# A change to a kernel

A Trainium2 kernel in raw Bass. Each change is traced through the code before it is run; then its result is given, and at the end why.

## The inputs

From the reference program:

~~~python
D_MODEL = 1024
BATCH = 1
SEQ = 256
DEPTH = 1
A_HEADS = 8
A_HEAD_DIM = 64
A_WIDTH = A_HEADS * A_HEAD_DIM
MOBA_BLOCK = 256
MOBA_TOPK = 3
MOBA_Q_CHUNK = 32
REL_BUCKETS = 32
REL_MAX_DIST = 128
B_HEADS = 8
B_HEAD_DIM = 64
B_WIDTH = B_HEADS * B_HEAD_DIM
DECAY_LORA = 64
AAA_LORA = 64
GATE_LORA = 160
GN_EPS = 64e-5
COL_A = 3 * A_WIDTH
COL_B = 3 * B_WIDTH + DECAY_LORA + AAA_LORA + GATE_LORA
COL_G = 2 * D_MODEL
TOTAL_IN = COL_A + COL_B + COL_G
PEER_HEADS = 8
PEER_NKEYS = 128
PEER_EXPERTS = PEER_NKEYS * PEER_NKEYS
PEER_TOPK = 16
PEER_QDIM = 256
PEER_HALF = PEER_QDIM // 2
PEER_CHUNK = 128
RMS_EPS = 1e-6
NEG = -1e30
kernel_name = 'moba_rwkv7_peer_hybrid'
_drawn_inputs = setup_inputs
def setup_inputs(seed: int = 0) -> dict:
    key = jax.random.key(seed)
    ks = jax.random.split(key, 26)
    f32 = jnp.float32
    L = DEPTH
    def nrm(k, shape, scale):
        return jax.random.normal(k, shape, f32) * scale
    ratio = jnp.arange(B_WIDTH, dtype=f32) / (B_WIDTH - 1)
    return {
        'x': nrm(ks[0], (BATCH, SEQ, D_MODEL), 1.0),
        'norm1_g': 1.0 + nrm(ks[1], (L, D_MODEL), 0.02),
        'w_in': nrm(ks[2], (L, D_MODEL, TOTAL_IN), D_MODEL ** -0.5),
        'rwkv_mu': jax.random.uniform(ks[3], (L, COL_B), f32),
        'w0': (-6.5 + 5.0 * ratio ** 0.85)[None, :] + nrm(ks[4], (L, B_WIDTH), 0.1),
        'w_lora_up': nrm(ks[5], (L, DECAY_LORA, B_WIDTH), 0.1),
        'a0': nrm(ks[6], (L, B_WIDTH), 0.1),
        'a_lora_up': nrm(ks[7], (L, AAA_LORA, B_WIDTH), AAA_LORA ** -0.5),
        'g_lora_up': nrm(ks[8], (L, GATE_LORA, B_WIDTH), GATE_LORA ** -0.5),
        'k_k': 0.85 + nrm(ks[9], (L, B_WIDTH), 0.05),
        'k_a': 1.0 + nrm(ks[10], (L, B_WIDTH), 0.05),
        'r_k': nrm(ks[11], (L, B_HEADS, B_HEAD_DIM), 0.1),
        'lnx_g': 1.0 + nrm(ks[12], (L, B_WIDTH), 0.02),
        'lnx_b': nrm(ks[13], (L, B_WIDTH), 0.02),
        'w_proj_a': nrm(ks[14], (L, A_WIDTH, D_MODEL), A_WIDTH ** -0.5),
        'w_proj_b': nrm(ks[15], (L, B_WIDTH, D_MODEL), B_WIDTH ** -0.5),
        'w_out': nrm(ks[16], (L, D_MODEL, D_MODEL), D_MODEL ** -0.5),
        'norm2_g': 1.0 + nrm(ks[17], (L, D_MODEL), 0.02),
        'peer_wq': nrm(ks[18], (L, D_MODEL, PEER_HEADS * PEER_QDIM), D_MODEL ** -0.5),
        'peer_subkeys': nrm(ks[19], (L, PEER_HEADS, 2, PEER_NKEYS, PEER_HALF), PEER_HALF ** -0.5),
        'peer_u': nrm(ks[20], (L, PEER_EXPERTS, D_MODEL), D_MODEL ** -0.5),
        'peer_v': nrm(ks[21], (L, PEER_EXPERTS, D_MODEL), 0.5),
        'rel_bias': nrm(ks[22], (A_HEADS, REL_BUCKETS), 0.5),
        'normf_g': 1.0 + nrm(ks[23], (D_MODEL,), 0.02),
    }
def setup_inputs(seed=0):
    import zlib
    import numpy as np
    out = dict(_drawn_inputs(seed))
    spreads = {}
    factors = {'lnx_g': 2.976, 'lnx_b': 2.873, 'normf_g': 2.902}
    for name, (base, spread) in spreads.items():
        noise = np.random.default_rng([zlib.crc32(name.encode()), seed]).standard_normal(out[name].shape)
        drawn = base * np.exp(spread * noise) if base else spread * noise
        out[name] = jnp.asarray(drawn.astype(out[name].dtype))
    for name, factor in factors.items():
        out[name] = (out[name] * factor).astype(out[name].dtype)
    return out
~~~

## The kernel

This version passes the check below. Parts that the changes do not touch are left out, as marked.

~~~python
import math
from contextlib import ExitStack
import concourse.bass as bass
from concourse import mybir
F32 = mybir.dt.float32
F32R = mybir.dt.float32r
F16 = mybir.dt.float16
U32 = mybir.dt.uint32
ALU = mybir.AluOpType
ACT = mybir.ActivationFunctionType
AX_X = mybir.AxisListType.X
P = 128
# ... lines 13 to 15 left out
KT = D // P
HEADS = 8
HD = 64
W = HEADS * HD
# ... lines 20 to 29 left out
LO_FIRST = 1
WIDE = list(range(18, 26))
PLAIN_UNITS = 6
NKEYS = 128
TOPK = 16
LO_QUERY = 3
# ... lines 36 to 45 left out
GATED_UNITS = NKEYS - FIRST
REPEATS = [P // tokens for tokens in GROUPS]
GATHERS = sum(GROUPS)
COLUMNS = [slice(0, GROUPS[0]), slice(GROUPS[0], GATHERS)]
PICKS_IN = 16 * (2 * sum(REPEATS) - 2)
# ... lines 51 to 63 left out
def block_program(nc, x_t, w_in, w_proj, w_out, w_q, u_t, u_rows, v_t, vecs, gain_row, lora_wa, lora_g, rel_bias_t, bucket_onehot,
                  consts, subkeys_t, out):
    with ExitStack() as ctx:
# ... lines 67 to 115 left out
        bias_dram = nc.dram_tensor("bias_rows", [HEADS, 512], F32, kind="Internal").ap()
# ... lines 117 to 156 left out
        Sb = area(0, 3072, HEADS, 384)
        vtokA = area(5120, 1024, NT, W)
        PT2 = area(7168, 1024, HEADS, P)
        PT01 = hot[:].rearrange("p a b c d -> p (a b c d)").rearrange("p (h k) -> p h k", h=HEADS)
# ... lines 161 to 205 left out
        cand = area(28160, HEADS * PAIRS, HEADS, PAIRS)
        bp = area(28160 + HEADS * PAIRS, P).bitcast(U32)
        bpf = area(28160 + HEADS * PAIRS + P, P)
# ... lines 209 to 238 left out
        lo_dve = sem("lo_made_by_vector")
        lo_pool = sem("lo_made_by_gpsimd")
# ... lines 241 to 294 left out
        staged_made, picks_in = sem("gathered_picks_staged"), sem("picks_and_rows_repeated")
# ... lines 296 to 303 left out
        U_OUT = U_PROJ + KT
        U_Q = U_OUT + KT
        U_U = U_Q + 2 * HEADS
        U_V = U_U + NKEYS
        def unit_bank(g):
            if g in MIX_AT:
                return MIX_AT.index(g) % 3
# ... lines 311 to 313 left out
        def value_slot(j):
            return lo[:, (U_V + j) % 4, :] if j < RAW else lo_pairs[j // 2 - 2][:, j % 2, :]
        def value_raw(j):
            return raw[:, (U_V + j) % 4, :] if j < RAW else raw_pairs[j // 2 - 2][:, j % 2, :]
# ... lines 318 to 325 left out
        def value_landing(j):
            w = (U_V + j) % 4
            return (landed[w], len(range(w, U_V, 4))) if j < RAW else (more_landed[j - RAW], 0)
        block = ctx.enter_context(nc.Block())
        @block.sync
        def _(sp):
# ... lines 332 to 342 left out
            sp.dma_start(con[:, C_M4:NCONST], consts[:, C_M4:NCONST]).then_inc(mask_in, 16)
            for g in range(RAW, U_PROJ):
                sp.wait_ge(unit_done, g - 3)
                load(w_in[g], g % 4)
                if g == BIAS_OUT:
                    sp.wait_ge(rows_sb, 1)
                    sp.dma_start(bias_dram, rowsb[0:HEADS, :]).then_inc(rows_out, 16)
                q = g - BIAS_IN
                if q == 0:
                    sp.wait_ge(rows_out, 16)
                if 0 <= q < 4:
                    h0, qt = 4 * (q // 2), q % 2
                    src = bass.AP(bias_dram.tensor, 512 * h0 + T - P - qt * P, [[1, P], [512, 4], [1, P + P * qt]])
                    sp.dma_start(Sb[:, h0:h0 + 4, P * qt:P * qt + P + P * qt], src).then_inc(bias_in, 16)
            for g in range(U_PROJ, U_OUT):
                sp.wait_ge(unit_done, g - 3)
                load(w_proj[g - U_PROJ], g % 4)
            for g in range(U_OUT, U_Q):
                sp.wait_ge(unit_done, g - 3)
                load(w_out[g - U_OUT], g % 4)
            for g in range(U_Q, U_U):
                sp.wait_ge(unit_done, g - 3)
                load(w_q[g - U_Q], g % 4)
                if g == U_Q + 3:
                    sp.wait_ge(h_made, 8)
                    sp.dma_start(subk, subkeys_t).then_inc(subk_in, 16)
            def load_expert(i, j):
                sp.wait_ge(unit_done, 4 * i + (U_U + j - 3))
                load(u_t[4 * i + j], (U_U + j) % 4)
            copies = [(n, times, q) for n, times in enumerate(REPEATS) for q in range(times)]
            def rows_repeated(n, times, q):
                tokens = GROUPS[n]
                sp.dma_start(repeated[n][tokens * q:tokens * q + tokens], repeated[n][0:tokens]).then_inc(picks_in, 16)
            def picks_spread(n, times, q):
                tokens, at = GROUPS[n], (P - TG, P - GROUPS[1])[n]
                sp.dma_start(picks[tokens * q:tokens * q + tokens, :, COLUMNS[n]],
                             staged[at:at + tokens, :, tokens * q:tokens * q + tokens]).then_inc(picks_in, 16)
            with sp.Fori(0, 2) as i:
                for j in range(RAW):
                    load_expert(i, j)
            sp.wait_ge(xrep_sb, 4)
            for m, copy in enumerate(copies):
                load_expert(2 + m // 4, m % 4)
                if copy[2]:
                    rows_repeated(*copy)
            with sp.Fori(2 + len(copies) // 4, SPREAD_AT) as i:
                for j in range(RAW):
                    load_expert(i, j)
            sp.wait_ge(staged_made, 2)
            sp.wait_ge(picks_ps, 3)
            for m, copy in enumerate(copies):
                load_expert(SPREAD_AT + m // 4, m % 4)
                picks_spread(*copy)
            with sp.Fori(SPREAD_AT + len(copies) // 4, NKEYS // 4) as i:
                for j in range(RAW):
                    load_expert(i, j)
            def load_value(u, j):
                sp.dma_start(value_raw(j), v_t[u]).then_inc(value_landing(j)[0], 16)
            for j in range(RAW):
                sp.wait_ge(unit_done, U_V + j - 3)
                load_value(j, j)
            sp.wait_ge(coef_made, GATED_UNITS + 2)
            for j in range(RAW, 2 * RAW):
                load_value(j, j)
            sp.dma_start(gain_all, gain_row.to_broadcast([P, D])).then_inc(gain_in, 16)
            with sp.Fori(1, NKEYS // 8) as i:
                for j in range(2 * RAW):
                    sp.wait_ge(unit_done, 8 * i + (U_V + j - 7))
                    load_value(8 * i + j, j)
            for tile in range(NT):
                sp.wait_ge(fin_sb, tile + 1)
                sp.dma_start(out_tiles[tile, :, 512:D], result[:, tile, 512:D]).then_inc(stored, 16)
            sp.wait_ge(stored, 64)
        @block.tensor
        def _(pe):
# ... lines 418 to 424 stand in the diff
                pe.wait_ge(lo_sem, lo_count)
            def product(ps, s, mh, ml, k0=0, k1=KT, tile_ready=None):
                for k in range(k0, k1):
                    if tile_ready:
                        tile_ready(k)
                    c = slice(P * k, P * k + P)
                    mm(ps, hi[:, s, c], mh[:, k, :], start=(k == k0), stop=False)
                    mm(ps, hi[:, s, c], ml[:, k, :], start=False, stop=False)
                    last = mm(ps, lo[:, s, c], mh[:, k, :], start=False, stop=(k == k1 - 1))
                return last
            def wide_product(bank, s, both, low_ready, tile_ready=None):
                for k in range(KT):
                    if tile_ready:
                        tile_ready(k)
                    mm(PS[:, bank, :], hi[:, s, P * k:P * k + P], both[:, k].rearrange("p s t -> p (s t)"), start=(k == 0),
                       stop=False, skip_group_check=True)
                pe.wait_ge(lo_pool, low_ready)
                for k in range(KT):
                    last = mm(PS[:, bank, 0:T], lo[:, s, P * k:P * k + P], both[:, k, 0, :], start=False, stop=(k == KT - 1),
                              skip_group_check=True)
                return last
            def spread_rms(bank):
                pe.wait_ge(root_made, 1)
                for t in range(NT):
                    last = mm(PS[:, bank, P * t:P * t + P], rms[:, t:t + 1].to_broadcast([P, P]), ident, start=True,
                              stop=True)
                last.then_inc(rms_ps, 1)
            def low_part_made(n):
                def wait(k):
                    if n == 0:
                        pe.wait_ge(xl_dve, k + 1)
                    elif k < XL_POOL:
                        pe.wait_ge(xl_pool, k + 1)
                    else:
                        pe.wait_ge(xl_dve, KT + k - XL_POOL + 1)
                return wait
            pe.sem_inc(act_evac, 2)
            pe.sem_inc(hot_ps, 2)
            pe.wait_ge(ones_made, 2)
            for _ in range(16):
                mm(PS[:, 3, 0:224], warm[:, 0:P], warm[:, 0:224], start=True, stop=True)
            for q in range(4):
                pe.wait_ge(sq_dve, q + 1)
                for k in (2 * q, 2 * q + 1):
                    last = mm(PS[:, 7, 0:T], ones, sq[:, k, :], start=(k == 0), stop=(k == KT - 1))
            last.then_inc(ss_ps, 1)
            def low_last(g):
                pe.wait_ge(hi_made, g + 1)
                for k in range(KT):
                    c = slice(P * k, P * k + P)
                    if g == 0:
                        pe.wait_ge(uh_made, k + 1)
                        pe.wait_ge(ul_made, k + 1)
                    mm(PS[:, g, 0:T], hi[:, g, c], uh[:, k, :], start=(k == 0), stop=False)
                    mm(PS[:, g, 0:T], hi[:, g, c], ul[:, k, :], start=False, stop=False)
                if g == 0:
                    pe.wait_ge(lo_dve, 1)
                else:
                    pe.wait_ge(lo_pool, g + 1 - LO_FIRST)
                for k in range(KT):
                    last = mm(PS[:, g, 0:T], lo[:, g, P * k:P * k + P], uh[:, k, :], start=False, stop=(k == KT - 1))
                last.then_inc(unit_done, 1)
            low_last(0)
            low_last(1)
            low_last(2)
            def in_unit(g, tile_ready=None):
                pe.wait_ge(hi_made, g + 1)
                if g not in WIDE:
                    pe.wait_ge(lo_pool, g + 1 - LO_FIRST)
                before = [p for p in range(g) if unit_bank(p) == unit_bank(g) and p not in range(26, 30)]
                if before and before[-1] in WIDE:
                    pe.wait_ge(halves_in, WIDE.index(before[-1]) + 1)
                elif before and before[-1] in MIX_AT:
                    pe.wait_ge(mix_made, MIX_AT.index(before[-1]) + 1)
                elif before:
# ... lines 500 to 502 left out
                if g in WIDE:
                    wide_product(unit_bank(g), g % 4, xb, g + 1 - LO_FIRST).then_inc(unit_done, 1)
# ... lines 505 to 575 left out
            def value_unit(g):
                splits_ready(g, lo_pool, g + 1 - LO_FIRST)
# ... lines 578 to 589 left out
            for h in range(HEADS):
# ... lines 591 to 646 left out
            pe.wait_ge(sc_sb, HEADS)
# ... lines 648 to 704 left out
            pe.wait_ge(pt_sb, 2 * HEADS)
# ... lines 706 to 724 left out
            for h in range(HEADS):
# ... lines 726 to 737 left out
            for g in range(U_PROJ, U_OUT):
                k = g - U_PROJ
                splits_ready(g, lo_pool, g + 1 - LO_FIRST)
# ... lines 741 to 746 left out
            for g in range(U_OUT, U_Q):
                k = g - U_OUT
                splits_ready(g, lo_pool, g + 1 - LO_FIRST)
# ... lines 750 to 755 left out
            def query_unit(i, j, tile_ready=None, first=False):
                pe.wait_ge(hi_made, 4 * i + (U_Q + j + 1))
                w, both_out = (U_Q + j) % 4, PS[:, j, :].rearrange("p (s t) -> p s t", s=2)
# ... lines 759 to 762 left out
                if first and j == 0:
                    pe.wait_ge(lo_dve, LO_FIRST + 1)
                elif first:
                    pe.wait_ge(lo_pool, U_Q - LO_FIRST + j)
                else:
                    pe.wait_ge(lo_dve, 4 * i + (U_Q + j + 1 + LO_DVE_Q))
# ... lines 769 to 789 left out
            with pe.Fori(2, 4) as i:
# ... lines 791 to 804 left out
            def expert_unit(i, j, tile_ready=None):
                pe.wait_ge(hi_made, 4 * i + (U_U + j + 1))
                w, o = (U_U + j) % 4, PS[:, U_BANKS[j], :]
# ... lines 808 to 812 left out
                pe.wait_ge(lo_pool, 4 * i + (LO_POOL_IN + j + 1))
# ... lines 814 to 836 left out
            evacs += U_U - U_Q
# ... lines 838 to 843 left out
            with pe.Fori(1, PICKS_AT + 1) as i:
# ... lines 845 to 852 left out
            with pe.Fori(PICKS_AT + 1, FIRST // 4) as i:
# ... lines 854 to 860 left out
            with pe.Fori(FIRST // 4 + 1, NKEYS // 4 - 2) as i:
# ... lines 862 to 864 left out
            for j in range(4):
                pe.wait_ge(coef_made, GATED_UNITS - 8 + j - 3 + 2)
                if GATED_UNITS - 8 + j < SECOND:
                    gated_unit(NKEYS // 4 - 2, j)
                else:
                    expert_unit(NKEYS // 4 - 2, j)
            for j in range(4):
                pe.wait_ge(coef_made, GATED_UNITS - 4 + j - 3 + 2)
                expert_unit(NKEYS // 4 - 1, j)
            def wide_value(j, c, start=False, u=8):
                return mm(PS[:, V_BANKS[c], 0:2 * TD].rearrange("p (s t) -> p s t", s=2),
                          hi[:, (U_V + j) % 4, P * c:P * c + P], coef_slot(u + j)[:, :, 0:TD], start=start, stop=False,
# ... lines 877 to 880 left out
            def value_ready(i, j):
                pe.wait_ge(hi_made, 8 * i + (U_V + j + 1))
                pe.wait_ge(gh_made, 8 * i + (j + 1))
                pe.wait_ge(gl_made, 8 * i + (j + 1))
            def whole_unit(i, j):
# ... lines 886 to 888 left out
                pe.wait_ge(lo_dve, 8 * i + (U_V + j + 1 + LO_DVE_V))
# ... lines 890 to 893 left out
            for c in range(KT - 1):
                if V_BANKS[c] in U_BANKS:
                    pe.wait_ge(coef_made, GATED_UNITS - 1 + U_BANKS.index(V_BANKS[c]))
                wide_value(0, c, start=True, u=0)
            pe.wait_ge(lo_pool, LO_POOL_V + 1)
# ... lines 899 to 906 left out
            pe.wait_ge(lo_pool, LO_POOL_V + 2)
# ... lines 908 to 912 left out
            with pe.Fori(1, NKEYS // 8 - 1) as i:
                for j in range(8):
                    whole_unit(i, j)
            final = NKEYS // 8 - 1
# ... lines 917 to 924 left out
            for c in range(KT):
# ... lines 926 to 929 left out
                if c == 0:
                    pe.wait_ge(lo_dve, 8 * final + (U_V + 7 + 1 + LO_DVE_V))
# ... lines 932 to 944 left out
        def _(act):
# ... lines 946 to 995 left out
            def gate_evac(*gs):
                for g in gs:
                    nc.scalar.activation(gate(GATE_AT.index(g)), finished(g), ACT.Sigmoid).then_inc(act_evac, 1)
            def gate_copy(*gs):
                for g in gs:
                    nc.scalar.copy(gate(GATE_AT.index(g)), finished(g)).then_inc(act_evac, 1)
# ... lines 1002 to 1012 left out
            nc.scalar.copy(rowsb[0:HEADS, :], PS[0:HEADS, 3, :]).then_inc(rows_sb, 1)
# ... lines 1014 to 1160 left out
            for g in range(U_OUT, U_Q):
# ... lines 1162 to 1167 left out
            def query_evac(i, j, cast=True):
                if cast:
                    hi_ahead(U_Q, i, j)
                act.wait_ge(unit_done, 4 * i + (U_Q + j + 1))
                nc.scalar.copy(qT[:, 4 * i + j, :], PS[:, j, T:2 * T]).then_inc(act_evac, 1)
            hi_ahead(U_Q, 0, 0)
# ... lines 1174 to 1182 left out
            with act.Fori(2, 4) as i:
# ... lines 1184 to 1193 left out
            def right_copy(i, j):
                act.wait_ge(unit_done, 4 * i + (U_U + j + 1))
# ... lines 1196 to 1200 left out
            for j in range(4):
                hi_ahead(U_U, 0, j)
# ... lines 1203 to 1210 left out
            with act.Fori(1, PICKS_AT) as i:
                for j in range(4):
                    hi_ahead(U_U, i, j)
                    right_copy(i, j)
                    first_half_gelu(i, j - 2)
            hi_ahead(U_U, PICKS_AT, 0)
            right_copy(PICKS_AT, 0)
            first_half_gelu(PICKS_AT, -2)
            hi_ahead(U_U, PICKS_AT, 1)
# ... lines 1220 to 1224 left out
            for j in (2, 3):
                hi_ahead(U_U, PICKS_AT, j)
                right_copy(PICKS_AT, j)
                first_half_gelu(PICKS_AT, j - 2)
            with act.Fori(PICKS_AT + 1, FIRST // 4) as i:
                for j in range(4):
                    hi_ahead(U_U, i, j)
# ... lines 1232 to 1242 left out
            def value_hi(i, j):
                arrival, before = value_landing(j % 8)
                act.wait_ge(arrival, 16 * (i + j // 8) + 16 * before + 16)
                nc.scalar.copy(hi[:, (U_V + j) % 4, :], value_raw(j % 8)).then_inc(hi_made, 1)
            def second_right_copy(i, j, last=False):
                if last and j >= 2:
                    value_hi(0, j - 2)
                else:
                    hi_ahead(U_U + FIRST, i, j)
                act.wait_ge(unit_done, 4 * i + (U_U + FIRST + j + 1))
# ... lines 1253 to 1265 left out
            with act.Fori(1, final - 2) as i:
# ... lines 1267 to 1276 left out
            def make_gh(i, j):
                act.wait_ge(unit_done, 4 * i + (U_V + j - 3))
# ... lines 1279 to 1290 left out
            act.wait_ge(unit_done, U_V)
# ... lines 1292 to 1296 left out
            with act.Fori(1, 3) as i:
# ... lines 1298 to 1301 left out
            with act.Fori(3, DOTS_DONE) as i:
                for j in range(8):
                    value_ahead(i, j)
            for j in range(4):
                value_ahead(DOTS_DONE, j)
            act.wait_ge(rows_used, LAST_DOT + 1)
            nc.scalar.activation(pick_dot[:, late_dots], pick_dot[:, late_dots], ACT.Gelu).then_inc(dots_gelu, 1)
            for j in range(4, 8):
                value_ahead(DOTS_DONE, j)
            with act.Fori(DOTS_DONE + 1, NKEYS // 8 - 1) as i:
                for j in range(8):
                    value_ahead(i, j)
            for j in range(6):
                value_ahead(NKEYS // 8 - 1, j)
            nc.scalar.preload_act_table(ACT.Sqrt)
            def squares(h, n):
                act.wait_ge(fin_ps, 4 * h + 4)
                b = 2 * h + n
                nc.scalar.activation(sq.rearrange("p a b -> p (a b)")[:, 512 * b:512 * b + 512], PS[:, OUT_AT[h][n], :],
                                     ACT.Square, accum_out=rms[:, b:b + 1]).then_inc(fin_sq, 1)
            def first_columns(n):
                act.wait_ge(fin_inv, n + 1)
                root = rms[:, 2 + n:3 + n]
                nc.scalar.activation(root, root, ACT.Sqrt).then_inc(fin_root, 1)
                act.wait_ge(fin_root, n + 1)
                act.wait_ge(gained, n + 1)
                nc.scalar.activation(result[:, n, 0:512], PS[:, OUT_AT[0][n], :], ACT.Copy, scale=root).then_inc(fin_act, 1)
            for h in range(2):
                for n in range(NT):
                    squares(h, n)
            for n in range(NT):
                first_columns(n)
                act.wait_ge(fin_act, n + 1)
                nc.scalar.dma_start(out_tiles[n, :, 0:512], result[:, n, 0:512]).then_inc(stored, 16)
        @block.gpsimd
        def _(pool):
            def make_lo(base, i, j):
                pool.wait_ge(hi_made, 4 * i + (base + j + 1))
                w = (base + j) % 4
                nc.gpsimd.tensor_tensor(lo[:, w, :], raw[:, w, :], hi[:, w, :].bitcast(F32),
                                        ALU.subtract).then_inc(lo_pool, 1)
            def operand_low():
                for k in range(XL_POOL):
                    pool.wait_ge(xh_made, KT + k + 1)
                    nc.gpsimd.tensor_tensor(xl[:, k, :], xn[:, k, :], xh[:, k, :].bitcast(F32),
                                            ALU.subtract).then_inc(xl_pool, 1)
            pool.wait_ge(lo_dve, 1)
            for g in range(1, 33):
                make_lo(g, 0, 0)
            for lv, size in enumerate(LEVELS):
                for q in range(4):
                    s = 4 * lv + q
                    if lv:
                        pool.wait_ge(x_sb, s - 3)
                    else:
                        pool.wait_ge(xt_dve, 1)
                    old, new = WT[:, pairs(q), :], VT[(lv + 1) % 2][:, pairs(q), :]
                    if size >= HD // 2:
                        pool.wait_ge(kept, columns_kept(s) - (2 if size < HD else 1))
                    if size == HD:
                        nc.gpsimd.tensor_copy(VA[half_rows(1), pairs(q), :], VT[1][half_rows(1), pairs(q), :]).then_inc(kept, 1)
                    elif size == HD // 2:
                        nc.gpsimd.tensor_copy(half_block(new, 0, 1), half_block(old, 0, 1)).then_inc(kept, 1)
                        pool.wait_ge(kept, columns_kept(s) - 1)
                        nc.gpsimd.tensor_copy(half_block(new, 1, 1), half_block(old, 1, 1)).then_inc(kept, 1)
                    else:
                        nc.gpsimd.tensor_copy(crossing(new, size), crossing(old, size)).then_inc(kept, 1)
            pool.wait_ge(kept, columns_kept(STEPS - 1))
            for g in range(33, U_Q):
                make_lo(g, 0, 0)
            for j in range(1, 1 + LO_QUERY):
                make_lo(U_Q, 0, j)
            operand_low()
            def gather(g):
                dots, n = ROW_WORK[g]
                rows = u_rows if dots else v_t.rearrange("n p d -> (n p) d")
# ... lines 1378 to 1389 stand in the diff
                        pool.wait_ge(rows_used, g + 1 - SLOTS)
                    gather(g)
            make_lo(U_V, 0, 0)
            make_lo(U_V, 0, 1)
            for g in range(len(GATHER_AT), 2 * GATHERS):
                pool.wait_ge(rows_used, g + 1 - SLOTS)
                gather(g)
        @block.vector
        def _(dve):
            steps = [0]
            def link(ins):
                steps[0] += 1
                ins.then_inc(dve_step, 1)
                dve.wait_ge(dve_step, steps[0])
            V = nc.vector
            def make_lo(base, i, j):
                w = (base + j) % 4
                dve.wait_ge(hi_made, 4 * i + (base + j + 1))
                V.tensor_tensor(lo[:, w, :], raw[:, w, :], hi[:, w, :].bitcast(F32),
                                ALU.subtract).then_inc(lo_dve, 1)
            def per_channel(a):
                return vec[:, a:a + 1]
            def rms_inverse(dst, src, inv):
                link(V.tensor_scalar(dst, src, 1.0 / D, RMS_EPS, ALU.mult, ALU.add))
                V.reciprocal(dst, dst).then_inc(inv, 1)
            def rms_scale(n, gain, bank, k0=0, k1=KT):
                if n:
                    dve.wait_ge(rms_ps, 1)
                for k in range(k0, k1):
                    V.scalar_tensor_tensor(out=normed(n, k), in0=xT[:, k, :], scalar=per_channel(gain + k),
                                           in1=PS[:, bank, 0:T], op0=ALU.mult, op1=ALU.mult).then_inc(scaled, 1)
            def operand_low(n, k0, k1):
                for k in range(k0, k1):
                    dve.wait_ge(xh_made, KT * n + (k if n else k | 1) + 1)
                    V.tensor_tensor(xl[:, k, :], normed(n, k), xh[:, k, :].bitcast(F32),
                                    ALU.subtract).then_inc(xl_dve, 1)
            V.memset(warm[:].bitcast(F32), 1.0).then_inc(ones_made, 1)
            V.memset(ones, 1.0).then_inc(ones_made, 1)
            V.memset(lg1, 0.0).then_inc(dve_step, 1)
            V.memset(relb[0:64, :], NEG).then_inc(dve_step, 1)
            steps[0] += 2
            V.memset(gn_eps, GN_EPS).then_inc(eps_made, 1)
            V.memset(rms_eps, RMS_EPS).then_inc(eps_made, 1)
            def unit_halves(*gs):
                for g in gs:
                    if g < U_QKV + CT:
                        v, right = query_reversed(qA[:, g - U_QKV, :]), PS[:, unit_bank(g), T:2 * T]
                        right = right.rearrange("p (n t) -> p n t", t=P)
                    else:
                        v, right = kA[:, g - U_QKV - CT, :], PS[:, unit_bank(g), T:2 * T]
                    dve.wait_ge(act_evac, copied(g))
                    V.tensor_tensor(v, right, v, ALU.add).then_inc(halves_in, 1)
            def expert_halves(i, j):
                dve.wait_ge(right_u, 4 * i + (j + 1))
                left = PS[:, U_BANKS[j], 0:TD]
                V.tensor_tensor(left, left, coef[:, 4 * i + j, :], ALU.add).then_inc(halves_u, 1)
            summed, columns_done = [0], [0]
            def ranked(columns):
                columns_done[0] += columns + RANK_FIXED
# ... lines 1449 to 1454 stand in the diff
                x2 = xT[:, 2 * q:2 * q + 2, :]
                V.tensor_tensor(sq[:, 2 * q:2 * q + 2, :], x2, x2, ALU.mult).then_inc(sq_dve, 1)
            def split_low(*ks):
                for k in ks:
                    dve.wait_ge(uh_made, k + 1)
                    V.scalar_tensor_tensor(out=ul[:, k, :], in0=xT[:, k, :], scalar=per_channel(V_N1 + k),
                                           in1=uh[:, k, :].bitcast(F32), op0=ALU.mult, op1=ALU.subtract).then_inc(ul_made, 1)
            square_x(0)
            square_x(1)
            split_low(0, 1)
            square_x(2)
            square_x(3)
            split_low(2, 3, 4, 5, 6, 7)
            make_lo(0, 0, 0)
            dve.wait_ge(x_root, 1)
            V.reciprocal(x_rms, x_root_sb).then_inc(x_rms_made, 1)
            dve.wait_ge(vec_in, 16)
            V.tensor_scalar(vec[:, V_KEEP:V_KEEP + NMIX], vec[:, V_MU:V_MU + NMIX], -1.0, 1.0, ALU.mult,
                            ALU.add).then_inc(keep_made, 1)
            def rescale(g):
                dve.wait_ge(unit_done, g + 1)
                V.tensor_tensor(PS[:, unit_bank(g), 0:T], PS[:, unit_bank(g), 0:T], x_rms, ALU.mult).then_inc(unit_scaled, 1)
            def mix_in(*gs):
                for g in gs:
                    if MIX_AT[g] < PLAIN_UNITS:
                        dve.wait_ge(unit_scaled, g + 1)
                    dve.wait_ge(mix_half, g + 1)
                    V.scalar_tensor_tensor(out=mix[g][:, 1:T], in0=PS[:, unit_bank(MIX_AT[g]), 0:T - 1], scalar=per_channel(V_MU + g),
                                           in1=mix[g][:, 1:T], op0=ALU.mult, op1=ALU.add).then_inc(mix_made, 1)
            dve.wait_ge(x_rms_made, 1)
            rescale(0)
            dve.wait_ge(x_inv_made, 1)
            rms_scale(0, V_N1, 7, 0, 2)
            mix_in(0)
            rms_scale(0, V_N1, 7, 2, 4)
            rescale(1)
            operand_low(0, 0, 2)
            mix_in(1)
            rescale(2)
            rms_scale(0, V_N1, 7, 4, 6)
            operand_low(0, 2, 4)
            mix_in(2)
            dve.wait_ge(xl_dve, 2)
            rms_scale(0, V_N1, 7, 6, 8)
            operand_low(0, 4, 6)
            rescale(3)
            operand_low(0, 6, 8)
            V.memset(Lz[:, :, 0:1], 0.0)
            mix_in(3)
            rescale(4)
            mix_in(4)
            rescale(5)
            dve.wait_ge(lor_sb, 2)
            link(V.memset(scan_ones, 1.0))
            def scan(*cs):
                for c in cs:
                    dve.wait_ge(lor_sb, 4 * (c // 2) + c % 2 + 1)
                    last = V.tensor_tensor_scan(Lz[:, c, 1:T + 1], scan_ones, lw[:, c, :], 0.0, ALU.mult, ALU.add)
                return last
            decay = math.exp(-0.5)
            scan(0, 1)
            link(scan(2, 3))
            mix_in(5, 6)
            link(V.tensor_copy(mids, Lz[:, :, 0:T + 1:HD]))
            V.tensor_tensor(fall_0, mids[:, :, 1:4:2], Lz[:, :, 0:P + 1:P], ALU.subtract)
            V.tensor_scalar(small[:, 32:40].rearrange("p (c n) -> p c n", n=2), mids[:, :, 1:4:2], decay, None, ALU.mult)
            V.tensor_scalar(small[:, 40:48].rearrange("p (c n) -> p c n", n=2), mids[:, :, 1:4:2], -decay, None, ALU.mult)
            V.tensor_tensor(small[:, 52:56].unsqueeze(2), mids[:, :, 1:2], Lz[:, :, HD + P:HD + P + 1], ALU.subtract
                            ).then_inc(mid_made, 1)
            dve.wait_ge(lor_sb, 2 * CT)
            for c in range(CT):
                last = V.tensor_scalar(k2[:, c, :], aB[:, c, :], 1.0, per_channel(V_KA + c), ALU.subtract, ALU.mult)
            link(last)
            roots = PS[:, KK_BANKS[0]:KK_BANKS[1] + 1, :].rearrange("p b (c t) -> p (b c) t", c=2)
            dve.wait_ge(kk_root, 2)
# ... lines 1530 to 1597 left out
            for h in range(HEADS):
# ... lines 1599 to 1601 left out
            dve.wait_ge(sc_sb, HEADS)
# ... lines 1603 to 1706 left out
            for k in range(KT):
# ... lines 1708 to 1713 left out
                if k == 6:
                    make_lo(U_Q, 0, 0)
# ... lines 1716 to 1727 left out
            for j in range(4):
                make_lo(U_Q, 1, j)
# ... lines 1730 to 1733 left out
            with dve.Fori(2, 4) as i:
                for j in range(4):
                    make_lo(U_Q, i, j)
# ... lines 1737 to 1745 left out
            best_ps, sums_ps, scaled_ps = PS[:, 6, T:T + HEADS], PS[:, 6, T + 16:T + 32], PS[:, 6, T:2 * T]
            for n in range(NT):
                def top16(values, vals, idx):
                    N, columns = len(values), P if len(values) > HEADS else PAIRS
# ... lines 1750 to 1779 left out
                for i0, rows, cols, at in PAIR_BLOCKS:
                    shape = [P, HEADS, rows, cols]
# ... lines 1782 to 1786 left out
                top16([cand[:, h, :] for h in range(HEADS)], [bvs[:, n, 16 * h:16 * h + 16] for h in range(HEADS)],
                      [bp[:, 16 * h:16 * h + 16] for h in range(HEADS)])
# ... lines 1789 to 1820 left out
                V.tensor_tensor(b3, b3, best_ps.unsqueeze(2).to_broadcast([P, HEADS, TOPK]),
                                ALU.subtract).then_inc(shift_made, 1)
            for u in range(summed[0], 4 * PICKS_AT):
# ... lines 1824 to 1830 left out
            V.scalar_tensor_tensor(out=staged[tail_tokens, 0, :].bitcast(U32), in0=i2s[tail_tokens, 1, :], scalar=float(NKEYS),
# ... lines 1832 to 1883 left out
            dve.sem_inc(gates_used, 2)
# ... lines 1885 to 1888 left out
            fours = range(FIRST, NKEYS, 4)
# ... lines 1890 to 1911 left out
                if n + 2 < SECOND:
                    one_hots(i, j + 2)
                if early_dot is not None:
                    dot(early_dot)
                second_halves(i, j)
                gated(i, j - 1, min(4, SECOND + 3 - n))
            final = GATED_UNITS // 4 - 1
            for n in range(4, 4 * final):
                if n == (EARLY_STEPS + [4 * final - 1])[0]:
                    dve.wait_ge(picks_in, PICKS_IN)
                gated_step(n // 4, n % 4, EARLY_STEPS.index(n) if n in EARLY_STEPS else None)
            def make_gl_pair(i, j):
                dve.wait_ge(gh_made, 4 * i + (j + 2))
                V.tensor_tensor(xb[:, j:j + 2, 1, 0:TD], coef[:, bass.ds(4 * i + j, 2), :], xb[:, j:j + 2, 0, 0:TD].bitcast(F32),
                                ALU.subtract).then_inc(gl_made, 2)
            def row_added(g):
                n = ROW_WORK[g][1]
                sums = row_sums[0 if n < GROUPS[0] else 1]
                dve.wait_ge(rows_in[g % SLOTS], 16 * (g // SLOTS) + 16)
                if n in (0, GROUPS[0]):
                    V.tensor_scalar(sums, rows_at[g % SLOTS], pick_coef[:, n:n + 1], None, ALU.mult).then_inc(rows_used, 1)
                    return
                dve.wait_ge(rows_used, g)
                V.scalar_tensor_tensor(out=sums, in0=rows_at[g % SLOTS], scalar=pick_coef[:, n:n + 1], in1=sums, op0=ALU.mult,
                                       op1=ALU.add).then_inc(rows_used, 1)
            def pick_coefs(n):
                dve.wait_ge(dots_gelu, 2 - n)
                part = COLUMNS[n]
                link(V.tensor_tensor(pick_coef[:, part], pick_dot[:, part], pick_gate[:, part], ALU.mult))
            def value_operands(i, q):
                make_gl_pair(2 * i + q // 2, q % 2 * 2)
                dve.wait_ge(hi_made, 8 * i + (U_V + 2 * q + 2))
                V.tensor_tensor(value_pair(q, lo, lo_pairs), value_pair(q, raw, raw_pairs), value_pair(q % 2, hi, None).bitcast(F32),
                                ALU.subtract).then_inc(lo_dve, 2)
            for j in range(4):
                second_halves(final, j)
                gated(final, j - 1, SECOND + 3 - 4 * final - j)
                if j == 1:
                    for u in range(2):
                        dve.wait_ge(gh_made, u + 1)
                        V.tensor_tensor(coef_slot(u)[:, 1, 0:TD], coef[:, u, :], coef_slot(u)[:, 0, 0:TD].bitcast(F32),
                                        ALU.subtract).then_inc(gl_made, 1)
            gated(final, 3, SECOND - 4 * final - 1)
            dve.wait_ge(coef_made, GATED_UNITS + 2)
            g = len(EARLY_STEPS)
            for q in range(1, NKEYS // 2):
                value_operands(q // 4, q % 4)
                while g < min(2 * GATHERS, ROWS_AFTER[q]):
                    if ROW_WORK[g][0]:
                        dot(g)
                    else:
                        if ROW_WORK[g][1] in (0, GROUPS[0]):
                            pick_coefs(0 if ROW_WORK[g][1] == 0 else 1)
                        row_added(g)
                    g += 1
            for c in range(KT):
                dve.wait_ge(acc_done, c + 1)
                both = PS[:, V_BANKS[c], :]
                link(V.tensor_tensor(xT[:, c, :], both[:, TD:TD + T], xT[:, c, :], ALU.add))
                V.tensor_tensor(xT[:, c, 0:TD], both[:, 0:TD], xT[:, c, 0:TD], ALU.add).then_inc(tail_made, 1)
            dve.wait_ge(gain_in, 16)
            dve.wait_ge(fin_sq, 2)
            for n in range(NT):
                first_half = PS[:, OUT_AT[0][n], :]
                V.tensor_tensor(first_half, first_half, gain_all[:, 0:512], ALU.mult).then_inc(gained, 1)
            link(V.tensor_scalar(rms[:, 0:2], rms[:, 0:2], D * RMS_EPS, None, ALU.add))
            def mean_inverse(n):
                total = rms[:, 2 + n:3 + n]
                dve.wait_ge(fin_sq, 3 + n)
                link(V.tensor_scalar(total, total, rms[:, n:n + 1], 1.0 / D, ALU.add, ALU.mult))
                V.reciprocal(total, total).then_inc(fin_inv, 1)
            for n in range(NT):
                mean_inverse(n)
            for n in range(NT):
                dve.wait_ge(fin_root, n + 1)
# ... lines 1987 to 1995 stand in the diff
ROWS_AFTER = [EARLY + (len(ROW_WORK) - EARLY) * q // (NKEYS // 2 - 3) for q in range(NKEYS // 2)]
LAST_DOT = GATHERS - 1
DOTS_DONE = (next(q for q in range(NKEYS // 2) if ROWS_AFTER[q] > LAST_DOT) + 2) // 4
XL_POOL = 5
RANK_FIXED, RANK_PER_UNIT = 190, 2110
KK_BANKS = [6, 7]
S_BANKS = [6, 7, 4, 5]
U_BANKS = [0, 1, 4, 5]
V_BANKS = [6, 7, 2, 3, 0, 1, 4, 5]
OUT_AT = [(6, 7), (2, 3)]
PROJ_BANKS = [6, 7, 0, 1]
OUT_BANKS = [2, 3, 4, 5]
REL_ROW = 2
BIAS_OUT, BIAS_IN = 9, 12
MAT_ORDER = [8 * n + 4 * h + c for n in range(2) for c in range(4) for h in range(2)]
def chunk_head(m):
    return m // 8, HD * (m % 8 // 4), m % 4
def shape_constants(np):
    r = np.arange(P)
    c = np.zeros((P, NCONST), np.float32)
    c[:, C_ID:C_ID + P] = np.eye(P)
    c[:, C_CEN:C_CEN + P] = np.eye(P) - (r[:, None] // HD == r[None, :] // HD) / HD
    c[:, C_BLK:C_BLK + P] = r[:, None] // HD == r[None, :] // HD
    c[:, C_IOTA:C_IOTA + P] = r[None, :]
    strict, incl = r[None, :] > r[:, None], r[None, :] >= r[:, None]
    for n, m in enumerate((strict, incl, strict[:, ::-1], incl[:, ::-1], strict.T, incl.T)):
        c[:, C_M4 + P * n:C_M4 + P * n + P] = m
    def lower_left(n):
        t, s = r[:, None], r[None, :]
        return (t // (2 * n) == s // (2 * n)) & (t // n % 2 == 1) & (s // n % 2 == 0)
    low, even = lower_left(1), (r // 2 % 2 == 0)[None, :]
    def diagonal(full):
        return np.concatenate([full[0:HD, 0:HD], full[HD:P, HD:P]], axis=0)
    unit = np.eye(P)
    c[:, C_NM1:C_NM1 + HD] = diagonal(unit - 1.0 * ((low.T & even) | (low & ~even)))
    c[:, C_NM1 + HD:C_NM1 + 2 * HD] = diagonal(unit - 1.0 * ((low.T & ~even) | (low & even)))
    c[:, C_NM1 + 2 * HD:C_NM1 + 3 * HD] = diagonal(unit)
    c[:, C_NM1 + 3 * HD:C_NM1 + 4 * HD] = diagonal(lower_left(HD // 2) | lower_left(HD // 2).T)
    for k, n in enumerate(LEVELS[:-2]):
        c[:, C_LV + HD * k:C_LV + HD * k + HD] = diagonal(lower_left(n) | lower_left(n).T)
    hot = np.zeros((33, 512), np.float32)
    for m in range(512):
        n = T - 1 - m
        if n < 0:
            b = 32
        elif n < 16:
            b = n
        else:
            f = np.float32(np.log(np.float32(n) / np.float32(16))) / np.float32(math.log(128 / 16))
            b = min(16 + int(np.float32(f) * np.float32(16)), 31)
        hot[b, m] = 1
    return c, hot
def kernel(**inputs):
    import numpy as _np
    import concourse.bacc as _bacc
    from concourse import mybir as _mybir
    from concourse.bass_utils import run_bass_kernel_spmd as _run
    i = {k: _np.asarray(v) for k, v in inputs.items()}
    def units(w):
        n = w.shape[1] // P
        return _np.ascontiguousarray(w.reshape(KT, P, n, P).transpose(2, 1, 0, 3)).reshape(n, P, D)
    def cols(a):
        return a.reshape(-1, P).T
    w = i['w_in'][0]
    o = 3 * W
    lora = slice(o + 3 * W, o + 3 * W + 2 * LORA)
    n_in = 2 * o + 2 * LORA + GLORA
    spare = _np.zeros((D, 2 * P - GLORA), w.dtype)
    w_all = _np.concatenate([w[:, lora], w[:, o + W:o + 2 * W], w[:, lora.stop:n_in], spare, w[:, o:o + W],
                             w[:, o + 2 * W:o + 3 * W], w[:, 0:o], w[:, n_in + 3 * P:]], axis=1)
    early = [w[:, n_in + P * k:n_in + P * k + P] for k in range(3)]
    w_all = _np.concatenate([w_all[:, 0:10 * P], early[0], w_all[:, 10 * P:11 * P], early[1], w_all[:, 11 * P:12 * P],
                             early[2], w_all[:, 12 * P:]], axis=1)
    m = i['rwkv_mu'][0]
    mu = _np.concatenate([m[3 * W:3 * W + 2 * LORA], m[W:2 * W], m[3 * W + 2 * LORA:], spare[0], m[0:W], m[2 * W:3 * W]])
# ... lines 2071 to 2076 left out
    arrays = {
# ... lines 2078 to 2082 left out
        'u_units': i['peer_u'][0].reshape(NKEYS, NKEYS, KT, P).transpose(1, 3, 2, 0).reshape(NKEYS, P, D),
        'u_rows': i['peer_u'][0].reshape(NKEYS, NKEYS, D).transpose(1, 0, 2).reshape(NKEYS * NKEYS, D),
        'v_units': i['peer_v'][0].reshape(NKEYS, NKEYS, D).transpose(1, 0, 2),
# ... lines 2086 to 2092 left out
        'subkeys_t': i['peer_subkeys'][0].reshape(2 * HEADS, NKEYS, P).transpose(2, 0, 1),
# ... lines 2094 to 2104 left out
~~~

## The check

Each version is built for the chip and then run in the instruction-level simulator with its race detector on. The run must end, and the outputs must be finite and agree with the reference within bounds. A version can fail by a data race, a semaphore race, a deadlock, NaN or inf, wrong values, a read of memory that it has not written, or a refusal by the build. The simulator fills memory that was never written with NaN and refuses most reads of bytes that still belong to an earlier tile. The race detector takes semaphore waits and drains, with what follows from them, as order. Queue order serves between TensorE's matmuls and transposes, except in the row-tile case below; on another engine it does not order a compute instruction's write after an earlier compute instruction's read, whatever the distance. It also counts as data races, when nothing orders them, two engines on one PSUM bank and 32-partition quadrant, reads included; two matmuls from different row tiles of one tiling mode into one bank and quadrant; and two Pool instructions in which different Q7 cores both read or both write the same 16 partitions, the cores being counted from each operand's start partition. A wait on an engine's compute instruction covers its earlier compute instructions. Most reads of SBUF or PSUM bytes last written under another tensor's name are refused, padding included.

## Change 1, to the kernel above

~~~diff
--- before.py
+++ after.py
@@ -418,7 +418,7 @@
             mm = nc.tensor.matmul
             LO_POOL_IN = U_Q - LO_FIRST + LO_QUERY
             LO_DVE_Q = LO_FIRST - LO_QUERY - U_Q
-            LO_DVE_V = LO_FIRST + 2 * HEADS - LO_QUERY - (U_V + 2)
+            LO_DVE_V = LO_FIRST + 2 * HEADS - LO_QUERY + len(LO_BY_VECTOR) - (U_V + 2)
             LO_POOL_V = LO_POOL_IN + NKEYS
             def splits_ready(g, lo_sem, lo_count):
                 pe.wait_ge(hi_made, g + 1)
@@ -1378,12 +1378,15 @@
                 nc.gpsimd.indirect_dma_start(
                     out=rows_at[g % SLOTS], out_offset=None, in_=rows,
                     in_offset=bass.IndirectOffsetOnAxis(ap=pick_row[:, n:n + 1], axis=0)).then_inc(rows_in[g % SLOTS], 16)
-            with pool.Fori(0, GATHER_AT[0] // 4) as i:
-                for j in range(4):
-                    make_lo(U_U, i, j)
-            pool.wait_ge(picks_in, PICKS_IN)
-            for u in range(GATHER_AT[0] // 4 * 4, NKEYS):
-                make_lo(U_U, u // 4, u % 4)
+            for u in range(NKEYS):
+                if u in LO_BY_VECTOR:
+                    pool.wait_ge(lo_dve, LO_FIRST + 2 * HEADS - LO_QUERY + LO_BY_VECTOR.index(u) + 1)
+                    pool.wait_ge(lo_pool, U_Q - LO_FIRST + LO_QUERY + u)
+                    pool.sem_inc(lo_pool, 1)
+                else:
+                    make_lo(U_U, u // 4, u % 4)
+                if u == GATHER_AT[0]:
+                    pool.wait_ge(picks_in, PICKS_IN)
                 if u in GATHER_AT:
                     g = GATHER_AT.index(u)
                     if g >= SLOTS:
@@ -1449,6 +1452,8 @@
                 if columns_done[0] >= RANK_PER_UNIT and summed[0] < 4 * PICKS_AT:
                     columns_done[0] -= RANK_PER_UNIT
                     expert_halves(summed[0] // 4, summed[0] % 4)
+                    if summed[0] + 2 in LO_BY_VECTOR:
+                        make_lo(U_U, (summed[0] + 2) // 4, (summed[0] + 2) % 4)
                     summed[0] += 1
             def square_x(q):
                 dve.wait_ge(x_in[q], 16)
@@ -1987,9 +1992,10 @@
                 V.scalar_tensor_tensor(out=result[:, n, 512:D], in0=PS[:, OUT_AT[1][n], :], scalar=rms[:, 2 + n:3 + n],
                                        in1=gain_all[:, 512:D], op0=ALU.mult, op1=ALU.mult).then_inc(fin_sb, 1)
 SPREAD_AT = 16
+LO_BY_VECTOR = [12, 28, 44]
 SLOTS, ROW_BLOCKS = 5, [0, 1, 2, 3, 5]
-EARLY_STEPS = []
-GATHER_AT = [104, 107, 110, 113, 116]
+EARLY_STEPS = [14, 19, 24, 29, 34, 39]
+GATHER_AT = [79, 84, 89, 94, 99, 104, 110, 112, 114, 116, 118]
 ROW_WORK = [(True, GROUPS[0] + n) for n in range(GROUPS[1])] + [(True, n) for n in range(GROUPS[0])]
 ROW_WORK += [(False, GROUPS[0] + n) for n in range(GROUPS[1])] + [(False, n) for n in range(GROUPS[0])]
 EARLY = len(EARLY_STEPS)
~~~

### Trace

1. The diff in order.
 - PE constants: `LO_DVE_V` gains `len(LO_BY_VECTOR)` = 3 (waits on `lo_dve`).
 - Pool: the `Fori` over expert units becomes an unrolled loop. Units 12, 28 and 44 are replaced by two waits and `sem_inc(lo_pool, 1)`. The `picks_in` wait moves to u = 79.
 - DVE `ranked`: after `expert_halves(summed)`, `make_lo` of unit summed + 2 when listed (reads `raw`, `hi`; writes `lo`; increments `lo_dve`).
 - Tables: `EARLY_STEPS` gets six entries and `GATHER_AT` eleven, from 79. `EARLY` becomes 6, so `ROWS_AFTER` and `DOTS_DONE` move.

2. Counts on `lo_dve`. Unit 0 gives 1; the 16 query units less Pool's three give 13, so 14 = `LO_FIRST + 2 * HEADS - LO_QUERY`. Units 12, 28, 44 bring 15, 16, 17, and Pool's waits ask for 14 + index + 1 = 15, 16, 17. Value pair (2, 3) brings 19. `whole_unit` waits 8i + U_V + j + 1 + `LO_DVE_V` = 8i + j + 16: value 2 asks 18, value 3 asks 19. The last value, 127, asks 8·15 + 7 + 16 = 143; the total is 17 + 2·63 = 143. The constant agrees.

3. Counts on `lo_pool`. Before expert u the count is (U_Q − 1) + 3 + u, exactly `U_Q - LO_FIRST + LO_QUERY + u`. At u = 12 Pool waits for all its own earlier subtractions, then adds one. PE's `expert_unit` asks 4i + `LO_POOL_IN` + j + 1, the same number. Could unit 13's increment meet unit 12's wait? It is issued after the `sem_inc`, which follows both waits, so the increments are ordered. `LO_POOL_V` + 1 and + 2 still match.

4. Can DVE overwrite `lo` while PE reads it? Unit 12 uses slot (U_U + 12) % 4, last read by unit 8. `make_lo` waits `hi_made` ≥ U_U + 13. The raw tile for unit 12 was loaded after `sp.wait_ge(unit_done, 4 * i + (U_U + j - 3))`, here U_U + 9, so unit 8 is finished. ACT's cast must follow that landing; the body of `hi_ahead` is left out, but Pool's old subtraction at that place carried the same `hi_made` wait for the same slot. PE's read of the new `lo` follows `lo_dve` → Pool → `lo_pool`. The reload of `raw` for unit 16 waits for unit 12. The operands are SBUF tiles already used by the query `make_lo`. This closes with ordering both before and after the write.

5. Does the new DVE wait cycle with ACT? It sits after `expert_halves(10)`, which waits `right_u` ≥ 11. ACT calls `hi_ahead(U_U, i, j)` before `right_copy(i, j)`, and `value_hi(0, j - 2)` in the last quartet at j = 2 is value 0, unit 128 = 126 + 2, so the cast runs two ahead. Therefore hi(12) precedes right copy 10, and DVE passes. PE unit 12 then waits for DVE two units closer than its bank wait does, which blocks nothing DVE needs for units 10 and 11.

6. Are all three units reached? The low part is made only inside `ranked`, while `summed[0] < 4 * PICKS_AT`; unit 44 needs `summed` = 42. The catch-up `for u in range(summed[0], 4 * PICKS_AT)` is not in the diff, so it gains no `make_lo` by any printed line. If ranking stops below 43 expert sums, Pool waits for `lo_dve` ≥ 17, which would come only with the value units, and the kernel hangs. Each sum costs 2110 columns. The printed `top16` call ranks eight `PAIRS` rows per n, and the P-column case is larger; five passes on 16 rows of 128 columns would yield 25,440 per n, and all ranking about 71,000 columns, or 33 sums. That uses an assumed pass count, and lines 1750 to 1820, which may call `ranked` on wide arrays, are left out, as is `PICKS_AT`. The deciding lines are absent, so this remains the main open risk rather than a finding.

7. Gathers and `picks_in`. At u = 79 the wait stands before `if u in GATHER_AT`, so gather 0 reads `pick_row` after all spread DMAs. SP spreads picks with loads of units 64 + m; load 64 + m needs unit 60 + m done. With Pool stopped after lo(79), PE can finish unit 79, so copies through m = 19 issue. The number of copies depends on `GROUPS`, which is left out. DVE also waits `picks_in` at n = 14, ahead of its first dot.

8. Slots. Gathers 0 to 4 (79, 84, 89, 94, 99) use fresh slots. Gather 5 at 104 waits `rows_used` ≥ 1; gather 10 at 118 waits 6, the sixth early dot at n = 39. Each gather g waits for dot g − 5, and each reader waits `16 * (g // SLOTS) + 16` on its own slot's semaphore, so one gather is in flight per semaphore. The Trainium skill warns that two DMAs in flight on one semaphore can pass a wait early; the `rows_used` wait excludes that here.

9. Could early dots and gathers form a cycle? Dot 0 at n = 14 needs gather 0, hence hi(79), cast before right copy 77 and after right copy 76. Unit 76 needs gating through unit 72: PE asks `GATED_UNITS - 8 + j - 3 + 2` for unit 120 + j, four units back. DVE has gated through unit `FIRST` + 12 before that dot, so `FIRST` ≥ 60 suffices. Dot 5 at n = 39 needs gather 5 at 104, which leaves the same margin: hi(104) follows unit 101, which needs unit 97, and `FIRST` + 37 ≥ 97. Pool's hold at 118 lets go if `FIRST` is below about 78. `SPREAD_AT` = 16 puts the picks at unit 64, which suits a `FIRST` in that range, though its line is left out.

10. Late rows. DVE resumes at `g = len(EARLY_STEPS)` = 6, and Pool at gather 11 waits `rows_used` ≥ 7. `DOTS_DONE` is (q + 2) // 4 for the pair q after which the last dot is done; ACT has by then run `value_ahead` for every pair up to q. If the q is 29, `DOTS_DONE` = 7 and values 0 to 59 are covered, exactly pair 29. If 30, 8, with more. The formula covers each remainder. The body of `dot` and its scratch are left out.

11. Weighing. Counters, slot reuse and gather rotation close on printed lines. The riskiest new access is DVE's write of `lo` for units 12, 28 and 44, closed by `make_lo`'s `hi_made` wait and Pool's `lo_dve` wait. The fault that could still be met is a hang at unit 44 should ranking sum too few units; nothing printed establishes it. The forecast is a pass, with deadlock as the alternative.

Verdict before the run: it passes the check (chance of passing: 66 in 100).

### Result

The version passed the check. It also gave the right result on a Trainium2 chip.

## Why change 1 passed

A near version failed with a semaphore race:

~~~text
SemaphoreRace: Pool (I-6452) increments semaphore 110:lo_made_by_gpsimd from 73 to 74 and is not ordered after PE (I-3289)'s wait for it >= 73, which can be met by Pool (I-6450) (incremented it to 73) and also by this update: on hardware the wait may pass after either.
~~~

From that version to this one:

~~~diff
--- before.py
+++ after.py
@@ -1382,4 +1382,5 @@
                 if u in LO_BY_VECTOR:
                     pool.wait_ge(lo_dve, LO_FIRST + 2 * HEADS - LO_QUERY + LO_BY_VECTOR.index(u) + 1)
+                    pool.wait_ge(lo_pool, U_Q - LO_FIRST + LO_QUERY + u)
                     pool.sem_inc(lo_pool, 1)
                 else:
~~~

The delicate line is Pool's `pool.sem_inc(lo_pool, 1)`, which stands in for a subtraction that DVE now makes. It is attached to no compute instruction. The skill page on PSUM states that the sequencer waits only for earlier engine instructions to be dispatched, so such an increment can fire while Pool's previous `tensor_tensor` still runs.

The reference's 5408 input columns and the 96 of `spare` give 5504 / 128 = 43 input units, so `U_Q` = 43 + 8 + 8 = 59 and `LO_POOL_IN` = 61. PE's expert unit 11 waits for 61 + 11 + 1 = 73. In the near version Pool reaches u = 12 holding only the `lo_dve` wait, which orders DVE's unit 12 but not Pool's own unit 11. The message fits: one Pool instruction takes the semaphore to 73, another to 74, and PE's wait for 73 can be met by either. PE could then read unit 11's `lo` before it is written; unit 11 as the pair is recounted from the code, not named in the message.

`pool.wait_ge(lo_pool, U_Q - LO_FIRST + LO_QUERY + u)` asks for 59 - 1 + 3 + 12 = 73 first, so the loose increment can only follow unit 11's completion. Units 28 and 44 get the same guard at 89 and 105. Before the change `make_lo` attached every increment to its subtraction.

The trace in hindsight. The forecast was right. Step 3 decided it: its "Pool waits for all its own earlier subtractions, then adds one" is an order that suffices. Its question, though, tested unit 13's increment, and step 11 named DVE's write as riskiest, so the early `sem_inc` against unit 11's wait was never spelled out.

Step 6's "about 71,000 columns, or 33 sums" is false: unit 44 needs the 43rd sum inside `ranked`, at least 43 · 2110 = 90,730 columns, provided left-out lines do not advance `summed`. The run ended, which settles that hang.

Steps 5, 6, 7, 9 and 10 leaned on left-out lines: `hi_ahead`, the ranking, `GROUPS`, `FIRST` and `value_ahead`. The passing run ended without a deadlock, which closes the doubts of steps 7 and 9. Step 10's "values 0 to 59 are covered, exactly pair 29" counts too few: ACT's last printed calls are `value_ahead(NKEYS // 8 - 1, j)` for j up to 5, that is 125, and values 126 and 127 must be cast too, so `value_ahead` casts two values ahead and 61 is reached; the step's conclusion stands.

To carry over. When a bare semaphore increment replaces one attached to a compute instruction, check that it is ordered after that engine's earlier increments on the same semaphore, or after the waits that count them, as well as after the work of the engine that took over.
